# A change to a kernel

A Trainium2 kernel in Tile for eight cores. Each change is traced through the code before it is run; then its result is given, and at the end why.

## The inputs

From the reference program:

~~~python
D_MODEL = 1024
BATCH = 1
SEQ = 1024
DEPTH = 1
CHUNK = 64
MIX_WIDTH = D_MODEL
POOL_WIDTH = MIX_WIDTH // 2
POOL_WINDOWS = (2, 4, 8, 16)
POOL_GROUPS = len(POOL_WINDOWS)
POOL_GROUP_DIM = POOL_WIDTH // POOL_GROUPS
HGRN_WIDTH = MIX_WIDTH - POOL_WIDTH
HGRN_EXPAND = 128
HGRN_HEADS = HGRN_WIDTH // HGRN_EXPAND
HGRN_DK = HGRN_EXPAND
HGRN_DV = HGRN_WIDTH // HGRN_HEADS
IN_COLS = POOL_WIDTH + 4 * HGRN_WIDTH
D_FF = 2816
CONV_WIDTH = 3
LN_EPS = 1e-5
RMS_EPS = 1e-6
ALPHA = (2.0 * DEPTH) ** 0.25
BETA = (8.0 * DEPTH) ** -0.25
kernel_name = "hymba_pool_hgrn2_deepnorm_block"
_first_inputs = setup_float32
_narrow_inputs = setup_float32
~~~

The reference program's inputs, by name, type and shape, before any split over the cores:

~~~text
x: bfloat16 [1, 1024, 1024]
w_in: bfloat16 [1, 1024, 2560]
pool_w: bfloat16 [1, 4, 128, 128]
pool_scale: bfloat16 [1, 512]
hgrn_lb: bfloat16 [2, 512]
hgrn_gnorm: bfloat16 [1, 128]
w_out: bfloat16 [1, 1024, 1024]
ln1_g: bfloat16 [1, 1024]
ln1_b: bfloat16 [1, 1024]
w_up: bfloat16 [1, 1024, 5632]
conv_w: bfloat16 [1, 3, 5632]
conv_b: bfloat16 [1, 5632]
w_down: bfloat16 [1, 2816, 1024]
ln2_g: bfloat16 [1, 1024]
ln2_b: bfloat16 [1, 1024]
~~~

## The kernel

This version passes the check below. Lines that stand in the diff are not repeated here, as marked.

~~~python
import numpy as np
import ml_dtypes
from concourse import mybir
import concourse.bass as bass
from concourse.kernels.custom_comms.mesh import tile_mesh_allgather_device, tile_mesh_alltoall_device
A = mybir.ActivationFunctionType
O = mybir.AluOpType
BF = mybir.dt.bfloat16
F32 = mybir.dt.float32
U16 = mybir.dt.uint16
ds = bass.ds
G8 = [list(range(8))]
ALPHA = 2.0 ** 0.25
WINDOWS = (2, 4, 8, 16)
NLEV = 5
FLOOR = 1.2e-7
def input_shard_spec():
    return {}
def _global_consts():
    t = np.arange(128)
    tau = t[:, None]
    tt = t[None, :]
# ... lines 23 to 30 stand in the diff
        r = s0 + H - 1
        mats.append(np.where(tt > r, span(r, tt), span(tt, r)))
# ... lines 33 to 43 stand in the diff
    for c in range(8):
        h, j = c // 2, c % 2
        w = WINDOWS[h]
        tau, tt = t[:, None], t[None, :]
        band = ((tau <= tt) & (tau > tt - w)).astype(np.float32)
        diag = band / w - np.eye(128)
        first = band / np.minimum(tt + 1, w) - np.eye(128)
        cross = ((tau - 128) > tt - w).astype(np.float32) / w
        halo = np.zeros((128, 128), np.float32)
        halo[:16] = cross[112:]
        out[c, :, 0:128] = first if j == 0 else diag
        out[c, :, 128:256] = diag
        out[c, :, 256:384] = cross
        out[c, :, 384:512] = 0.0 if j == 0 else halo
        out[c, :, 512:640] = halo
    return out.astype(ml_dtypes.bfloat16)
def _flags():
    f = np.zeros((8, 128, 2), np.float32)
    for c in range(8):
        f[c, :, 0] = c % 2
    return f
def kernel(tc, ins, outs):
    nc = tc.nc
    V, S, G, T = nc.vector, nc.scalar, nc.gpsimd, nc.tensor
    D = nc.sync
    pid = nc.partition_id()
    h = nc.snap(pid // 2)
    j = nc.snap(pid % 2)
    x, w_in = ins["x"], ins["w_in"]
    gc_d = nc.inline_tensor(_global_consts(), name="gconst")
    cc_d = nc.inline_tensor(_core_consts(), name="cconst")
    fl_d = nc.inline_tensor(_flags(), name="fconst")
    from contextlib import ExitStack
    with ExitStack() as es:
# ... lines 78 to 110 stand in the diff
        S.dma_start(out=prm[3:4, :], in_=ins["pool_scale"][:, ds(h * 128, 128)])
# ... lines 112 to 153 stand in the diff
            n = 128 if m < 2 else 96
            T.transpose(pp[0:n, 16 + 8 * m:24 + 8 * m], cw[:, 128 * m:128 * m + n], ident[0:8, 0:8])
        prmT = cp.tile([128, 40], F32, name="prmT")
        V.memset(prmT[:], 0.0)
        V.tensor_copy(out=prmT[:, 0:12], in_=pp[:, 0:12])
        V.tensor_copy(out=prmT[:, 16:32], in_=pp[:, 16:32])
        V.tensor_copy(out=prmT[0:96, 32:40], in_=pp[0:96, 32:40])
# ... lines 161 to 288 stand in the diff
            V.tensor_tensor(out=x8k[:], in0=kT[:], in1=E[:, 0, 256:512], op=O.mult)
            lev = [(x8k, x8q)]
            for li, H in enumerate((8, 16, 32, 64)):
                X = wp.tile([128, 256], BF, name=f"X{H}", bufs=1)
                Ev = E[:, 1 + li // 2, 256 * (li % 2):256 * (li % 2) + 256].rearrange("p (n s i) -> p n s i", s=2, i=H)
                Xv = X[:].rearrange("p (n s i) -> p n s i", s=2, i=H)
                V.tensor_tensor(out=Xv[:, :, 0], in0=kT[:].rearrange("p (n s i) -> p n s i", s=2, i=H)[:, :, 0], in1=Ev[:, :, 0], op=O.mult)
                V.tensor_tensor(out=Xv[:, :, 1], in0=q2[:].rearrange("p (n s i) -> p n s i", s=2, i=H)[:, :, 1], in1=Ev[:, :, 1], op=O.mult)
                lev.append((X, X))
            qP = wp.tile([128, 256], BF, name="qP", bufs=1)
            V.tensor_tensor(out=qP[:], in0=q2[:], in1=E[:, 3, 0:256], op=O.mult)
            kS = wp.tile([128, 128], BF, name="kS", bufs=1)
# ... lines 301 to 306 stand in the diff
                pl = ps.tile([128, 2, 128], F32, name="pl", tag="s1", bufs=4)
                a_, b_ = lev[l]
                for b in range(2):
                    T.matmul(pl[:, b], lhsT=a_[:, 128 * b:128 * b + 128], rhs=b_[:, 128 * b:128 * b + 128], start=True, stop=True)
                V.copy_predicated(out=P[:], mask=mask(l), data=pl[:])
            p2 = ps.tile([128, 128], F32, name="p2", tag="s1", bufs=4)
# ... lines 313 to 318 stand in the diff
            T.matmul(pd[:, 1], lhsT=xp[:, 1], rhs=ccst[:, 128:256], start=True, stop=False)
            T.matmul(pd[:, 1], lhsT=xp[:, 0], rhs=ccst[:, 256:384], start=False, stop=True)
            dT = wp.tile([128, 2, 128], BF, name="dT", bufs=1)
            S.copy(out=dT[:], in_=pd[:])
            py = ps.tile([128, 256], F32, name="py", tag="s1", bufs=4)
            T.matmul(py[:], lhsT=pw[:], rhs=dT[:].rearrange("p b t -> p (b t)"), start=True, stop=True)
            ysend = wp.tile([128, 8, 2, 64], BF, name="ysend")
# ... lines 326 to 331 stand in the diff
            sin = wp.tile([128, 128], BF, name="sin")
            dd = wp.tile([128, 1], F32, name="dd")
            if w == 0:
                V.tensor_scalar(out=sin[:], in0=s0, scalar1=flg[:, 0:1], scalar2=None, op0=O.mult)
                V.tensor_tensor(out=dd[:], in0=sv2[:, 1, 128:129], in1=sv2[:, 1, 129:130], op=O.add)
                ss = wp.tile([128, 128], F32, name="ss")
                V.scalar_tensor_tensor(out=ss[:], in0=s0, scalar=dd[:], in1=s1, op0=O.mult, op1=O.add)
                st_state["S"] = ss
            else:
                ss = st_state["S"]
                V.scalar_tensor_tensor(out=dd[:], in0=sv2[:, 0, 128:129], scalar=-1.0, in1=sv2[:, 0, 129:130], op0=O.add, op1=O.add)
                t1 = wp.tile([128, 128], F32, name="t1s", bufs=1)
                V.scalar_tensor_tensor(out=t1[:], in0=ss[:], scalar=dd[:], in1=s0, op0=O.mult, op1=O.add)
                V.scalar_tensor_tensor(out=sin[:], in0=t1[:], scalar=flg[:, 0:1], in1=ss[:], op0=O.mult, op1=O.add)
            po = ps.tile([128, 256], F32, name="po", tag="s1", bufs=4)
            T.matmul(po[:, 0:128], lhsT=v[:, 0], rhs=P[:, 0], start=True, stop=False)
            T.matmul(po[:, 0:128], lhsT=sin[:], rhs=qP[:, 0:128], start=False, stop=True)
            T.matmul(po[:, 128:256], lhsT=v[:, 1], rhs=P[:, 1], start=True, stop=False)
            T.matmul(po[:, 128:256], lhsT=v[:, 0], rhs=P2[:], start=False, stop=False)
            T.matmul(po[:, 128:256], lhsT=sin[:], rhs=qt[:], start=False, stop=True)
            o2 = wp.tile([128, 256], BF, name="o2", bufs=1)
            S.activation(out=o2[:], in_=po[:], func=A.Square)
            pm = ps.tile([128, 256], F32, name="pm", tag="s1", bufs=4)
            T.matmul(pm[:], lhsT=ones_m, rhs=o2[:], start=True, stop=True)
            lr = wp.tile([128, 256], F32, name="lr", bufs=1)
            S.activation(out=lr[:], in_=pm[:], func=A.Ln, scale=1.0 / 128, bias=eps[:, 0:1])
            rs = wp.tile([128, 256], F32, name="rs", bufs=1)
            S.activation(out=rs[:], in_=lr[:], func=A.Exp, scale=-0.5)
            t2 = wp.tile([128, 256], BF, name="t2", bufs=1)
            V.tensor_tensor(out=t2[:], in0=po[:], in1=rs[:], op=O.mult)
# ... lines 362 to 375 stand in the diff
            V.tensor_tensor(out=q[:, 0:2], in0=pr[:, 0], in1=pr[:, 1], op=O.add)
            V.tensor_tensor(out=q[:, 2:3], in0=pr[:, 0, 0:1], in1=pr[:, 1, 0:1], op=O.subtract)
# ... lines 378 to 397 stand in the diff
                T.transpose(pz[:, k], zn[:, 128 * k:128 * k + 128], ident)
            for k in range(4):
                V.tensor_scalar(out=hs[:, k], in0=pz[:, k], scalar1=prmT[:, 4 + k:5 + k], scalar2=prmT[:, 8 + k:9 + k], op0=O.mult, op1=O.add)
            hT = wp.tile([128, 8, 4, 128], BF, name="hT", tag="big8")
            tile_mesh_allgather_device(tc, hT[:].rearrange("p r k t -> p r (k t)"), hs[:].rearrange("p k t -> p (k t)"), "R p f -> S p R f", replica_groups=G8, stream="h")
            hr = wp.tile([128, 512], BF, name="hr", bufs=1)
# ... lines 404 to 418 stand in the diff
                        c_, k = kt // 4, kt % 4
                        rhs = hT[:, :, k, :].rearrange("p (b c) (j i) -> p c j b i", c=2, j=2)[:, c_]
                        T.matmul(pu[:n, :], lhsT=w_up[:, part, kt, 128 * m:128 * m + n], rhs=rhs, start=kt == 0, stop=kt == 7)
                    u = wp.tile([128, 514], BF, name="u", bufs=3)
                    if w == 0:
                        G.memset(u[:n, 0:2], 0.0)
                    else:
                        G.tensor_copy(out=u[:n, 0:2], in_=tails[m, part][:n, :])
                    S.copy(out=u[:n, 2:514], in_=pu[:n, :])
                    if w == 0:
                        tl = cp.tile([128, 2], BF, name=f"tl{m}{part}")
                        G.tensor_copy(out=tl[:n, :], in_=u[:n, 512:514])
                        tails[m, part] = tl
# ... lines 432 to 464 stand in the diff
            V.tensor_tensor(out=ob[:], in0=o1[:], in1=rowB[:, 3], op=O.add)
            oall = wp.tile([128, 8, 512], BF, name="oall", tag="big8")
            tile_mesh_allgather_device(tc, oall[:], ob[:], "R p f -> S p R f", replica_groups=G8, stream="o")
# ... lines 468 to 478 stand in the diff
~~~

## The check

Each version is built for the chip and then run in the instruction-level simulator with its race detector on. The run must end, and the outputs must be finite and agree with the reference within bounds. A version can fail by a data race, a semaphore race, a deadlock, NaN or inf, wrong values, a read of memory that it has not written, or a refusal by the build. The simulator fills memory that was never written with NaN and refuses most reads of bytes that still belong to an earlier tile. Tile gives a tile its slot at its first write; tiles of one tag take their slots in the order in which the code first writes them, while other ready work may be reordered; a deadlock over slots is found when the kernel is built.

## Change 1, to the kernel above

~~~diff
--- before.py
+++ after.py
@@ -23,8 +23,7 @@
     def span(lo, hi):
         return ((tau > lo) & (tau <= hi)).astype(np.float32)
     r8 = (tt // 8) * 8 + 3
-    a8 = span(r8, tt) - span(tt, r8)
-    mats = [a8, -a8]
+    mats = [np.eye(128, dtype=np.float32), span(r8, tt) - span(tt, r8)]
     masks = [((tau // 8 == tt // 8) & (tau <= tt)).astype(np.float32)]
     for H in (8, 16, 32, 64):
         s0 = (tt // (2 * H)) * 2 * H
@@ -33,11 +32,8 @@
         masks.append(((tau >= s0) & (tau <= r) & (tt > r)).astype(np.float32))
     mats.append((tau <= tt).astype(np.float32))
     mats.append((tau > tt).astype(np.float32))
-    mats.append(np.ones((128, 128), np.float32))
-    mats.append(np.eye(128, dtype=np.float32))
-    mats.append((tau > tt).T.astype(np.float32).T)
     return np.concatenate(mats + masks, axis=1).astype(ml_dtypes.bfloat16)
-NMAT = 11
+NMAT = 8
 def _core_consts():
     out = np.zeros((8, 128, 5 * 128), np.float32)
     t = np.arange(128)
@@ -78,33 +74,32 @@
         cp = es.enter_context(tc.sbuf_pool(name="cp", bufs=1))
         wp = es.enter_context(tc.sbuf_pool(name="wp", bufs=2))
         ps = es.enter_context(tc.psum_pool(name="ps", bufs=1))
-        xin, xh = [], []
-        def load_x(w):
-            a = cp.tile([128, 2, 1024], BF, name=f"xin{w}")
-            D.dma_start(out=a[:], in_=x[0, ds(j * 256 + 512 * w, 256), :].rearrange("(b p) d -> p b d", p=128))
-            b = cp.tile([16, 1024], BF, name=f"xh{w}")
-            off = j * 240 if w == 0 else j * 256 + 496
-            D.dma_start(out=b[:], in_=x[0, ds(off, 16), :])
-            xin.append(a)
-            xh.append(b)
-        wi = {}
-        def load_win(nm, base, dst=None):
-            t_ = cp.tile([128, 8, 128], BF, name=f"w_{nm}") if dst is None else dst
-            ap = t_[:] if dst is None else dst
-            D.dma_start(out=ap, in_=w_in[0].rearrange("(k p) n -> p k n", p=128)[:, :, ds(h * 128 + base, 128)])
-            wi[nm] = t_
+        xin = [cp.tile([128, 2, 1024], BF, name=f"xin{w}") for w in range(2)]
+        xh = [cp.tile([16, 1024], BF, name=f"xh{w}") for w in range(2)]
         gcst = cp.tile([128, (NMAT + NLEV) * 128], BF, name="gcst")
+        w_f = cp.tile([128, 8, 128], BF, name="w_f")
+        w_qg = cp.tile([128, 8, 256], BF, name="w_qg")
         w_ix = cp.tile([128, 8, 256], BF, name="w_ix")
-        load_x(0)
-        load_win("f", 1024)
-        D.dma_start(out=gcst[:], in_=gc_d[:, :])
-        load_win("q", 512)
-        load_win("i", 1536, w_ix[:, :, 0:128])
-        load_win("xp", 0, w_ix[:, :, 128:256])
-        load_win("g", 2048)
-        flg = cp.tile([128, 2], F32, name="flg")
         lbB = cp.tile([128, 2, 128], BF, name="lbB")
         prm = cp.tile([12, 128], BF, name="prm")
+        flg = cp.tile([128, 2], F32, name="flg")
+        ccst = cp.tile([128, 5 * 128], BF, name="ccst")
+        pw = cp.tile([128, 128], BF, name="pw")
+        cw = cp.tile([8, 352], BF, name="cw")
+        w_out = cp.tile([128, 8, 512], BF, name="w_outt")
+        xres = cp.tile([128, 2, 512], BF, name="xres")
+        w_up = cp.tile([128, 2, 8, 352], BF, name="w_upt")
+        rowB = cp.tile([128, 4, 512], BF, name="rowB")
+        w_dn = cp.tile([128, 8, 3, 512], BF, name="w_dnt")
+        wiv = w_in[0].rearrange("(k p) n -> p k n", p=128)
+        def load_win(dst, base):
+            D.dma_start(out=dst, in_=wiv[:, :, ds(h * 128 + base, 128)])
+        def load_x(w):
+            off = j * 240 if w == 0 else j * 256 + 496
+            for b in range(2):
+                D.dma_start(out=xin[w][:, b], in_=x[0, ds(j * 256 + 512 * w + 128 * b, 128), :])
+            D.dma_start(out=xh[w][:], in_=x[0, ds(off, 16), :])
+        S.dma_start(out=gcst[:, 0:128], in_=gc_d[:, 0:128])
         S.dma_start(out=lbB[:], in_=ins["hgrn_lb"][:, ds(h * 128, 128)].unsqueeze(0).to_broadcast([128, 2, 128]))
         S.dma_start(out=prm[0:2, :], in_=ins["hgrn_lb"][:, ds(h * 128, 128)])
         S.dma_start(out=prm[2:3, :], in_=ins["hgrn_gnorm"][:, :])
@@ -112,42 +107,54 @@
         S.dma_start(out=prm[4:8, :], in_=ins["ln1_g"][0, ds(j * 512, 512)].rearrange("(k p) -> k p", p=128))
         S.dma_start(out=prm[8:12, :], in_=ins["ln1_b"][0, ds(j * 512, 512)].rearrange("(k p) -> k p", p=128))
         S.dma_start(out=flg[:], in_=fl_d[ds(pid, 1), :, :].rearrange("o p f -> (o p) f"))
-        ccst = cp.tile([128, 5 * 128], BF, name="ccst")
-        S.dma_start(out=ccst[:], in_=cc_d[ds(pid, 1), :, :].rearrange("o p f -> (o p) f"))
-        pw = cp.tile([128, 128], BF, name="pw")
-        S.dma_start(out=pw[:], in_=ins["pool_w"][0, ds(h, 1), :, :].rearrange("o p f -> (o p) f"))
-        cw = cp.tile([8, 352], BF, name="cw")
+        load_x(0)
+        load_win(w_f[:], 1024)
+        load_win(w_qg[:, :, 0:128], 512)
+        D.dma_start(out=gcst[:, 128:], in_=gc_d[:, 128:])
+        load_win(w_ix[:, :, 0:128], 1536)
+        load_win(w_qg[:, :, 128:256], 2048)
+        load_win(w_ix[:, :, 128:256], 0)
+        D.dma_start(out=ccst[:], in_=cc_d[ds(pid, 1), :, :].rearrange("o p f -> (o p) f"))
+        D.dma_start(out=pw[:], in_=ins["pool_w"][0, ds(h, 1), :, :].rearrange("o p f -> (o p) f"))
+        load_x(1)
         for part in range(2):
-            S.dma_start(out=cw[4 * part:4 * part + 3, :], in_=ins["conv_w"][0, :, ds(pid * 352 + 2816 * part, 352)])
-            S.dma_start(out=cw[4 * part + 3:4 * part + 4, :], in_=ins["conv_b"][:, ds(pid * 352 + 2816 * part, 352)])
-        load_x(1)
-        w_out = cp.tile([128, 8, 512], BF, name="w_outt")
-        D.dma_start(out=w_out[:], in_=ins["w_out"][0].rearrange("(k p) n -> p k n", p=128)[:, :, ds(j * 512, 512)])
-        xres = cp.tile([128, 2, 512], BF, name="xres")
+            D.dma_start(out=cw[4 * part:4 * part + 3, :], in_=ins["conv_w"][0, :, ds(pid * 352 + 2816 * part, 352)])
+            D.dma_start(out=cw[4 * part + 3:4 * part + 4, :], in_=ins["conv_b"][:, ds(pid * 352 + 2816 * part, 352)])
+        bulk = []
+        def bulk_load(out, in_, lag=2):
+            i_ = D.dma_start(out=out, in_=in_)
+            if len(bulk) >= lag:
+                tc.add_manual_dep(i_.ins, bulk[-lag].ins.name, mybir.DependencyInfo(mybir.DependencyClass.Sync, mybir.DependencyReason.DATA), reason="pace bulk loads")
+            bulk.append(i_)
+        wov = ins["w_out"][0].rearrange("(k p) n -> p k n", p=128)
+        for k in range(0, 8, 4):
+            bulk_load(w_out[:, k:k + 4], wov[:, k:k + 4, ds(j * 512, 512)])
         for w in range(2):
             for jj in range(2):
-                D.dma_start(out=xres[64 * jj:64 * jj + 64, w, :], in_=x[0, ds(h * 64 + 512 * w + 256 * jj, 64), ds(j * 512, 512)])
-        w_up = cp.tile([128, 2, 8, 352], BF, name="w_upt")
-        for part in range(2):
-            D.dma_start(out=w_up[:, part], in_=ins["w_up"][0].rearrange("(k p) n -> p k n", p=128)[:, :, ds(pid * 352 + 2816 * part, 352)])
-        rowB = cp.tile([128, 4, 512], BF, name="rowB")
+                bulk_load(xres[64 * jj:64 * jj + 64, w, :], x[0, ds(h * 64 + 512 * w + 256 * jj, 64), ds(j * 512, 512)])
+        wuv = ins["w_up"][0].rearrange("(k p) n -> p k n", p=128)
+        for k in range(0, 8, 4):
+            for part in range(2):
+                bulk_load(w_up[:, part, k:k + 4], wuv[:, k:k + 4, ds(pid * 352 + 2816 * part, 352)])
         for k, nm in enumerate(("ln1_g", "ln1_b", "ln2_g", "ln2_b")):
-            D.dma_start(out=rowB[:, k, :], in_=ins[nm][:, ds(j * 512, 512)].to_broadcast([128, 512]))
-        w_dn = cp.tile([128, 8, 3, 512], BF, name="w_dnt")
+            bulk_load(rowB[:, k, :], ins[nm][:, ds(j * 512, 512)].to_broadcast([128, 512]))
         wdv = ins["w_down"][0].rearrange("(r f) n -> f r n", f=352)
-        for m in range(3):
-            n = 128 if m < 2 else 96
-            D.dma_start(out=w_dn[:n, :, m, :], in_=wdv[128 * m:128 * m + n, :, ds(j * 512, 512)])
+        for r in range(0, 8, 4):
+            for m in range(3):
+                n = 128 if m < 2 else 96
+                bulk_load(w_dn[:n, r:r + 4, m, :], wdv[128 * m:128 * m + n, r:r + 4, ds(j * 512, 512)])
         def mat(k, n=1):
             return gcst[:, k * 128:(k + n) * 128]
-        ident = mat(9)
-        ones_m = mat(8)
+        ident = mat(0)
+        ones_t = cp.tile([128, 128], BF, name="ones_t")
+        V.memset(ones_t[:], 1.0)
+        ones_m = ones_t[:]
         def mask(l):
             return gcst[:, (NMAT + l) * 128:(NMAT + l + 1) * 128].bitcast(U16).unsqueeze(1).to_broadcast([128, 2, 128])
         eps = cp.tile([128, 3], F32, name="eps")
         V.memset(eps[:, 0:1], 1e-6)
         V.memset(eps[:, 1:2], 1e-5)
-        S.preload_act_table_set("gelu_apprx_tanh_and_others")
+        S.preload_act_table_set("natural_log_exp_and_others")
         pp = ps.tile([128, 64], BF, name="pp", tag="m", bufs=1)
         T.transpose(pp[:, 0:12], prm[:, :], ident[0:12, 0:12])
         for m in range(3):
@@ -161,128 +168,145 @@
         def cvp(m, part, k):
             n = 128 if m < 2 else 96
             return prmT[0:n, 16 + 8 * m + 4 * part + k:16 + 8 * m + 4 * part + k + 1]
-        a2 = cp.tile([128, 4], F32, name="a2")
-        V.tensor_tensor(out=a2[:, 0:1], in0=prmT[:, 0:1], in1=prmT[:, 1:2], op=O.subtract)
-        S.activation(out=a2[:, 1:2], in_=a2[:, 0:1], func=A.Tanh, scale=0.5)
-        V.tensor_scalar(out=a2[:, 2:3], in0=a2[:, 1:2], scalar1=-0.25, scalar2=0.25, op0=O.mult, op1=O.add)
-        V.tensor_scalar(out=a2[:, 3:4], in0=a2[:, 1:2], scalar1=0.25, scalar2=-0.25, op0=O.mult, op1=O.add)
-        a2B = cp.tile([128, 4, 128], F32, name="a2B")
-        V.tensor_tensor(out=a2B[:, 0], in0=lbB[:, 0], in1=lbB[:, 1], op=O.subtract)
-        S.activation(out=a2B[:, 1], in_=a2B[:, 0], func=A.Tanh, scale=0.5)
-        V.tensor_scalar(out=a2B[:, 2], in0=a2B[:, 1], scalar1=-0.25, scalar2=0.25, op0=O.mult, op1=O.add)
-        V.tensor_scalar(out=a2B[:, 3], in0=a2B[:, 1], scalar1=0.25, scalar2=0.75 + FLOOR, op0=O.mult, op1=O.add)
-        gn = cp.tile([128, 1], F32, name="gn")
-        V.tensor_scalar(out=gn[:], in0=prmT[:, 2:3], scalar1=0.5, scalar2=None, op0=O.mult)
+        lq = cp.tile([128, 6], F32, name="lq")
+        V.tensor_tensor(out=lq[:, 0:1], in0=prmT[:, 0:1], in1=prmT[:, 1:2], op=O.subtract)
+        V.tensor_scalar(out=lq[:, 1:2], in0=lq[:, 0:1], scalar1=40.0, scalar2=None, op0=O.min)
+        S.activation(out=lq[:, 2:3], in_=lq[:, 1:2], func=A.Exp)
+        S.activation(out=lq[:, 3:4], in_=lq[:, 2:3], func=A.Ln, bias=1.0)
+        V.tensor_scalar(out=lq[:, 4:5], in0=lq[:, 3:4], scalar1=-1.0, scalar2=None, op0=O.mult)
+        l1mlb = lq[:, 4:5]
+        lr_ = cp.tile([128, 4, 128], F32, name="lrow")
+        lbr = cp.tile([128, 2, 128], F32, name="lbr")
+        V.tensor_tensor(out=lr_[:, 0], in0=lbB[:, 1], in1=lbB[:, 0], op=O.subtract)
+        V.tensor_scalar(out=lr_[:, 1], in0=lr_[:, 0], scalar1=40.0, scalar2=None, op0=O.min)
+        S.activation(out=lr_[:, 2], in_=lr_[:, 1], func=A.Exp)
+        S.activation(out=lr_[:, 3], in_=lr_[:, 2], func=A.Ln, bias=1.0)
+        S.activation(out=lbr[:, 0], in_=lr_[:, 3], func=A.Exp, scale=-1.0)
+        lw_ = cp.tile([128, 3, 128], F32, name="lw_")
+        V.tensor_scalar(out=lw_[:, 0], in0=lr_[:, 0], scalar1=-1.0, scalar2=40.0, op0=O.mult, op1=O.min)
+        S.activation(out=lw_[:, 1], in_=lw_[:, 0], func=A.Exp)
+        S.activation(out=lw_[:, 2], in_=lw_[:, 1], func=A.Ln, bias=1.0)
+        S.activation(out=lbr[:, 1], in_=lw_[:, 2], func=A.Exp, scale=-1.0)
+        lbRow, omlRow = lbr[:, 0], lbr[:, 1]
         def bc2(ap):
             return ap.unsqueeze(1).to_broadcast([128, 2, 128])
         st_state = {}
-        def stage1(w):
+        def stage1(w, res):
             xT = wp.tile([128, 8, 272], BF, name="xT")
+            pts = []
             for b in range(2):
                 pt = ps.tile([128, 8, 128], BF, name="pt", tag="s1", bufs=4)
                 for k in range(8):
                     T.transpose(pt[:, k, :], xin[w][:, b, 128 * k:128 * k + 128], ident)
                 V.tensor_copy(out=xT[:, 0:4, 16 + 128 * b:144 + 128 * b], in_=pt[:, 0:4])
                 S.copy(out=xT[:, 4:8, 16 + 128 * b:144 + 128 * b], in_=pt[:, 4:8])
+            pf = ps.tile([128, 2, 128], F32, name="pf", tag="s1", bufs=4)
+            for b in range(2):
+                for k in range(8):
+                    T.matmul(pf[:, b], lhsT=xT[:, k, 16 + 128 * b:144 + 128 * b], rhs=w_f[:, k], start=k == 0, stop=k == 7)
+            fc = wp.tile([128, 2, 128], F32, name="fc", bufs=1)
+            V.tensor_scalar(out=fc[:], in0=pf[:], scalar1=-40.0, scalar2=None, op0=O.max)
+            e1 = wp.tile([128, 2, 128], F32, name="e1", bufs=1)
+            S.activation(out=e1[:], in_=fc[:], func=A.Exp, scale=-1.0)
+            L1 = wp.tile([128, 2, 128], F32, name="L1", bufs=1)
+            S.activation(out=L1[:], in_=e1[:], func=A.Ln, bias=1.0)
+            le = wp.tile([128, 2, 128], F32, name="le", bufs=1)
+            V.tensor_tensor(out=le[:], in0=e1[:], in1=bc2(lbRow), op=O.mult)
+            L2 = le
+            S.activation(out=L2[:], in_=le[:], func=A.Ln, bias=1.0)
+            sn = wp.tile([128, 2, 128], F32, name="sn", bufs=1)
+            G.tensor_tensor(out=sn[:], in0=fc[:], in1=L1[:], op=O.add)
+            lh = wp.tile([128, 2, 128], BF, name="lh", bufs=1)
+            V.tensor_tensor(out=lh[:], in0=L2[:], in1=L1[:], op=O.subtract)
+            yield
+            pfT = ps.tile([128, 256], F32, name="pfT", tag="s1", bufs=4)
+            for k in range(8):
+                T.matmul(pfT[:], lhsT=w_f[:, k], rhs=xT[:, k, 16:272], start=k == 0, stop=k == 7)
+            fcT = wp.tile([128, 256], F32, name="fcT", bufs=1)
+            V.tensor_scalar(out=fcT[:], in0=pfT[:], scalar1=-40.0, scalar2=None, op0=O.max)
+            pqg = ps.tile([128, 2, 256], F32, name="pqg", tag="s1", bufs=4)
+            for z in range(2):
+                for k in range(8):
+                    T.matmul(pqg[:, z], lhsT=w_qg[:, k, 128 * z:128 * z + 128], rhs=xT[:, k, 16:272], start=k == 0, stop=k == 7)
+            eT = wp.tile([128, 256], F32, name="eT", bufs=1)
+            S.activation(out=eT[:], in_=fcT[:], func=A.Exp, scale=-1.0)
+            LT = eT
+            S.activation(out=LT[:], in_=eT[:], func=A.Ln, bias=1.0)
+            sT = wp.tile([128, 256], F32, name="sT", bufs=1)
+            G.tensor_tensor(out=sT[:], in0=fcT[:], in1=LT[:], op=O.add)
+            kT = wp.tile([128, 256], BF, name="kT", bufs=1)
+            S.activation(out=kT[:], in_=sT[:], func=A.Exp, scale=-1.0, bias=l1mlb)
+            qc = wp.tile([128, 512], F32, name="qc", bufs=1)
+            V.tensor_scalar(out=qc[:], in0=pqg[:].rearrange("p z t -> p (z t)"), scalar1=-40.0, scalar2=None, op0=O.max)
+            S.activation(out=qc[:], in_=qc[:], func=A.Exp, scale=-1.0)
+            S.activation(out=qc[:], in_=qc[:], func=A.Ln, bias=1.0)
+            S.activation(out=qc[:], in_=qc[:], func=A.Exp, scale=-1.0)
+            qs = qc[:].rearrange("p (z t) -> p z t", z=2)
+            q2 = wp.tile([128, 256], BF, name="q2", bufs=1)
+            V.tensor_tensor(out=q2[:], in0=pqg[:, 0], in1=qs[:, 0], op=O.mult)
+            gate = wp.tile([128, 256], BF, name="gate")
+            V.scalar_tensor_tensor(out=gate[:], in0=pqg[:, 1], scalar=prmT[:, 2:3], in1=qs[:, 1], op0=O.mult, op1=O.mult)
+            yield
             pth = ps.tile([128, 8, 16], BF, name="pth", tag="s1", bufs=4)
             for k in range(8):
                 T.transpose(pth[:, k, :], xh[w][:, 128 * k:128 * k + 128], ident[0:16, 0:16])
             V.tensor_copy(out=xT[:, :, 0:16], in_=pth[:])
-            pf = ps.tile([128, 2, 128], F32, name="pf", tag="s1", bufs=4)
-            for b in range(2):
-                for k in range(8):
-                    T.matmul(pf[:, b], lhsT=xT[:, k, 16 + 128 * b:144 + 128 * b], rhs=wi["f"][:, k], start=k == 0, stop=k == 7)
-            tf = wp.tile([128, 2, 128], F32, name="tf", bufs=1)
-            S.activation(out=tf[:], in_=pf[:], func=A.Tanh, scale=0.5)
-            def projT(nm):
-                p = ps.tile([128, 256], F32, name="pT", tag="s1", bufs=4)
-                for k in range(8):
-                    T.matmul(p[:], lhsT=wi[nm][:, k], rhs=xT[:, k, 16:272], start=k == 0, stop=k == 7)
-                return p
-            pfT = projT("f")
-            tfT = wp.tile([128, 256], F32, name="tfT", bufs=1)
-            S.activation(out=tfT[:], in_=pfT[:], func=A.Tanh, scale=0.5)
-            kT = wp.tile([128, 256], BF, name="kT", bufs=1)
-            V.tensor_scalar(out=kT[:], in0=tfT[:], scalar1=a2[:, 3:4], scalar2=a2[:, 2:3], op0=O.mult, op1=O.add)
-            mf = wp.tile([128, 2, 128], F32, name="mf", bufs=1)
-            V.tensor_tensor(out=mf[:], in0=tf[:], in1=bc2(a2B[:, 2]), op=O.mult)
-            fg = wp.tile([128, 2, 128], F32, name="fg", bufs=1)
-            V.tensor_tensor(out=fg[:], in0=mf[:], in1=bc2(a2B[:, 3]), op=O.add)
-            kn = wp.tile([128, 2, 128], F32, name="kn", bufs=1)
-            G.tensor_tensor(out=kn[:], in0=bc2(a2B[:, 2]), in1=mf[:], op=O.subtract)
-            pqT = projT("q")
-            tq = wp.tile([128, 256], F32, name="tq", bufs=1)
-            S.activation(out=tq[:], in_=pqT[:], func=A.Tanh, scale=0.5)
-            q2 = wp.tile([128, 256], BF, name="q2", bufs=1)
-            V.scalar_tensor_tensor(out=q2[:], in0=tq[:], scalar=1.0, in1=pqT[:], op0=O.add, op1=O.mult)
-            pgT = projT("g")
-            tg = wp.tile([128, 256], F32, name="tg", bufs=1)
-            S.activation(out=tg[:], in_=pgT[:], func=A.Tanh, scale=0.5)
-            gg = wp.tile([128, 256], F32, name="gg", bufs=1)
-            V.scalar_tensor_tensor(out=gg[:], in0=tg[:], scalar=1.0, in1=pgT[:], op0=O.add, op1=O.mult)
-            gate = wp.tile([128, 256], BF, name="gate")
-            G.tensor_scalar(out=gate[:], in0=gg[:], scalar1=gn[:], scalar2=None, op0=O.mult)
             pix = ps.tile([128, 2, 256], F32, name="pix", tag="s1", bufs=4)
-            for b in range(2):
-                for k in range(8):
-                    T.matmul(pix[:, b], lhsT=xT[:, k, 16 + 128 * b:144 + 128 * b], rhs=w_ix[:, k], start=k == 0, stop=k == 7)
-            v = wp.tile([128, 2, 128], BF, name="v", bufs=1)
-            S.activation(out=v[:], in_=pix[:, :, 0:128], func=A.Copy, scale=0.5)
-            xp = wp.tile([128, 2, 128], BF, name="xp", bufs=1)
-            S.copy(out=xp[:], in_=pix[:, :, 128:256])
+            for z in range(2):
+                for b in range(2):
+                    for k in range(8):
+                        T.matmul(pix[:, z, 128 * b:128 * b + 128], lhsT=xT[:, k, 16 + 128 * b:144 + 128 * b], rhs=w_ix[:, k, 128 * z:128 * z + 128], start=k == 0, stop=k == 7)
+            vx = wp.tile([128, 4, 128], BF, name="vx", bufs=1)
+            V.tensor_copy(out=vx[:].rearrange("p a b -> p (a b)"), in_=pix[:].rearrange("p a b -> p (a b)"))
+            v, xp = vx[:, 0:2], vx[:, 2:4]
             pxh = ps.tile([16, 128], F32, name="pxh", tag="s1", bufs=4)
             for k in range(8):
                 T.matmul(pxh[:], lhsT=xT[:, k, 0:16], rhs=w_ix[:, k, 128:256], start=k == 0, stop=k == 7)
             xph = wp.tile([16, 128], BF, name="xph")
-            S.copy(out=xph[:], in_=pxh[:])
-            lf = wp.tile([128, 2, 128], F32, name="lf", bufs=1)
-            S.preload_act_table_set("natural_log_exp_and_others")
-            S.activation(out=lf[:], in_=fg[:], func=A.Ln)
-            lh = wp.tile([128, 2, 128], BF, name="lh", bufs=1)
-            V.tensor_copy(out=lh[:], in_=lf[:])
-            ll = wp.tile([128, 2, 128], BF, name="ll", bufs=1)
-            V.tensor_tensor(out=ll[:], in0=lf[:], in1=lh[:], op=O.subtract)
-            E = wp.tile([128, 4, 512], BF, name="E", bufs=1)
-            for bank in range(4):
-                pe = ps.tile([128, 2, 2, 128], F32, name="pe", tag="s1", bufs=4)
-                if bank < 3:
-                    for b in range(2):
-                        for z, l in enumerate((lh, ll)):
-                            T.matmul(pe[:, :, b, :], lhsT=l[:, b], rhs=mat(2 * bank, 2).rearrange("p (l t) -> p l t", l=2), start=z == 0, stop=z == 1)
-                else:
-                    for b in range(2):
-                        for z, l in enumerate((lh, ll)):
-                            T.matmul(pe[:, 0, b, :], lhsT=l[:, b], rhs=mat(6), start=z == 0, stop=z == 1)
-                    for z, l in enumerate((lh, ll)):
-                        T.matmul(pe[:, 1, 0, :], lhsT=l[:, 0], rhs=mat(7), start=z == 0, stop=z == 1)
-                    for z, l in enumerate((lh, ll)):
-                        T.matmul(pe[:, 1, 1, :], lhsT=l[:, 1], rhs=mat(6), start=z == 0, stop=False)
-                    for z, l in enumerate((lh, ll)):
-                        T.matmul(pe[:, 1, 1, :], lhsT=l[:, 0], rhs=ones_m, start=False, stop=z == 1)
-                S.activation(out=E[:, bank], in_=pe[:].rearrange("p l b t -> p (l b t)"), func=A.Exp)
-                if bank == 3:
-                    snd = wp.tile([128, 130], BF, name="snd")
-                    dt_ = wp.tile([128, 1], F32, name="dt_")
-                    S.activation(out=dt_[:], in_=pe[:, 1, 1, 127:128], func=A.Exp)
-                    V.tensor_copy(out=snd[:, 128:129], in_=dt_[:])
-                    V.tensor_tensor(out=snd[:, 129:130], in0=dt_[:], in1=snd[:, 128:129], op=O.subtract)
+            V.tensor_copy(out=xph[:], in_=pxh[:])
             pn = ps.tile([128, 2, 128], F32, name="pn", tag="s1", bufs=4)
-            for z, l in enumerate((lh, ll)):
-                T.matmul(pn[:, 0], lhsT=mat(10), rhs=l[:, 0], start=z == 0, stop=False)
-            for z, l in enumerate((lh, ll)):
-                T.matmul(pn[:, 0], lhsT=ones_m, rhs=l[:, 1], start=False, stop=z == 1)
-            for z, l in enumerate((lh, ll)):
-                T.matmul(pn[:, 1], lhsT=mat(10), rhs=l[:, 1], start=z == 0, stop=z == 1)
-            en = wp.tile([128, 2, 128], F32, name="en", bufs=1)
-            S.activation(out=en[:], in_=pn[:], func=A.Exp)
+            T.matmul(pn[:, 0], lhsT=mat(7), rhs=lh[:, 0], start=True, stop=False)
+            T.matmul(pn[:, 0], lhsT=ones_m, rhs=lh[:, 1], start=False, stop=True)
+            T.matmul(pn[:, 1], lhsT=mat(7), rhs=lh[:, 1], start=True, stop=True)
+            pd1 = ps.tile([128, 2], F32, name="pd1", tag="s1", bufs=4)
+            T.matmul(pd1[:, 0:1], lhsT=lh[:, 0], rhs=ones_t[:, 0:1], start=True, stop=False)
+            T.matmul(pd1[:, 0:1], lhsT=lh[:, 1], rhs=ones_t[:, 0:1], start=False, stop=True)
+            dn = wp.tile([128, 2, 128], F32, name="dn", bufs=1)
+            V.tensor_tensor(out=dn[:], in0=pn[:], in1=sn[:], op=O.subtract)
+            en = dn
+            S.activation(out=en[:], in_=dn[:], func=A.Exp)
             kh = wp.tile([128, 2, 128], BF, name="kh", bufs=1)
-            V.tensor_tensor(out=kh[:], in0=kn[:], in1=en[:], op=O.mult)
+            V.tensor_tensor(out=kh[:], in0=en[:], in1=bc2(omlRow), op=O.mult)
+            snd = wp.tile([128, 130], BF, name="snd")
+            dt_ = wp.tile([128, 1], F32, name="dt_")
+            S.activation(out=dt_[:], in_=pd1[:, 0:1], func=A.Exp)
+            V.tensor_copy(out=snd[:, 128:129], in_=dt_[:])
+            V.tensor_tensor(out=snd[:, 129:130], in0=dt_[:], in1=snd[:, 128:129], op=O.subtract)
             pS = ps.tile([128, 128], F32, name="pS", tag="s1", bufs=4)
             for b in range(2):
                 T.matmul(pS[:], lhsT=kh[:, b], rhs=v[:, b], start=b == 0, stop=b == 1)
             V.tensor_copy(out=snd[:, 0:128], in_=pS[:])
             srv = wp.tile([128, 8, 130], BF, name="srv")
             tile_mesh_allgather_device(tc, srv[:], snd[:], "R p f -> S p R f", replica_groups=G8, stream="st")
+            yield
+            E = wp.tile([128, 4, 512], BF, name="E", bufs=1)
+            pe = ps.tile([128, 2, 128], F32, name="pe", tag="s1", bufs=4)
+            for b in range(2):
+                T.matmul(pe[:, b, :], lhsT=lh[:, b], rhs=mat(1), start=True, stop=True)
+            S.activation(out=E[:, 0, 0:256], in_=pe[:].rearrange("p b t -> p (b t)"), func=A.Exp)
+            S.activation(out=E[:, 0, 256:512], in_=pe[:].rearrange("p b t -> p (b t)"), func=A.Exp, scale=-1.0)
+            for bank in range(1, 4):
+                pe = ps.tile([128, 2, 2, 128], F32, name="pe", tag="s1", bufs=4)
+                if bank < 3:
+                    for b in range(2):
+                        T.matmul(pe[:, :, b, :], lhsT=lh[:, b], rhs=mat(2 * bank, 2).rearrange("p (l t) -> p l t", l=2), start=True, stop=True)
+                else:
+                    for b in range(2):
+                        T.matmul(pe[:, 0, b, :], lhsT=lh[:, b], rhs=mat(6), start=True, stop=True)
+                    T.matmul(pe[:, 1, 0, :], lhsT=lh[:, 0], rhs=mat(7), start=True, stop=True)
+                    T.matmul(pe[:, 1, 1, :], lhsT=lh[:, 1], rhs=mat(6), start=True, stop=False)
+                    T.matmul(pe[:, 1, 1, :], lhsT=lh[:, 0], rhs=ones_m, start=False, stop=True)
+                S.activation(out=E[:, bank], in_=pe[:].rearrange("p l b t -> p (l b t)"), func=A.Exp)
             x8q = wp.tile([128, 256], BF, name="x8q", bufs=1)
             V.tensor_tensor(out=x8q[:], in0=q2[:], in1=E[:, 0, 0:256], op=O.mult)
             x8k = wp.tile([128, 256], BF, name="x8k", bufs=1)
@@ -301,6 +325,7 @@
             V.tensor_tensor(out=kS[:], in0=kT[:, 0:128], in1=E[:, 3, 256:384], op=O.mult)
             qt = wp.tile([128, 128], BF, name="qt", bufs=1)
             V.tensor_tensor(out=qt[:], in0=q2[:, 128:256], in1=E[:, 3, 384:512], op=O.mult)
+            yield
             P = wp.tile([128, 2, 128], BF, name="P")
             G.memset(P[:], 0.0)
             for l in range(NLEV):
@@ -313,6 +338,7 @@
             T.matmul(p2[:], lhsT=kS[:], rhs=qP[:, 128:256], start=True, stop=True)
             P2 = wp.tile([128, 128], BF, name="P2", bufs=1)
             S.copy(out=P2[:], in_=p2[:])
+            yield
             pd = ps.tile([128, 2, 128], F32, name="pd", tag="s1", bufs=4)
             T.matmul(pd[:, 0], lhsT=xp[:, 0], rhs=ccst[:, 0:128] if w == 0 else ccst[:, 128:256], start=True, stop=False)
             T.matmul(pd[:, 0], lhsT=xph[:], rhs=ccst[0:16, 384:512] if w == 0 else ccst[0:16, 512:640], start=False, stop=True)
@@ -326,6 +352,7 @@
             def dup(ap):
                 return ap.rearrange("p (b i) -> p b i", b=4).unsqueeze(2).to_broadcast([128, 4, 2, 64])
             V.tensor_scalar(out=ysend[:, :, 0, :].rearrange("p (b c) i -> p b c i", c=2), in0=dup(py[:]), scalar1=prmT[:, 3:4], scalar2=None, op0=O.mult)
+            yield
             sv2 = wp.tile([128, 2, 130], BF, name="sv2")
             V.tensor_copy(out=sv2[:], in_=srv[:, ds(2 * h, 2), :])
             s0, s1 = sv2[:, 0, 0:128], sv2[:, 1, 0:128]
@@ -362,14 +389,16 @@
             V.tensor_tensor(out=ysend[:, :, 1, :].rearrange("p (b c) i -> p b c i", c=2), in0=dup(t2[:]), in1=dup(gate[:]), op=O.mult)
             yrv = wp.tile([128, 2, 8, 64], BF, name="yrv")
             tile_mesh_alltoall_device(tc, yrv[:], ysend[:], "R p S a i -> S p a R i", replica_groups=G8, stream="y")
-            return yrv
-        def norm(z, nm):
+            res["y", w] = yrv
+            yield
+        def norm(z, nm, res):
             bs = wp.tile([128, 6], F32, name=f"bs{nm}")
             V.bn_stats(out=bs[:], in_=z[:])
             sv = wp.tile([128, 2], F32, name=f"sv{nm}")
             V.bn_aggr(out=sv[:], in_=bs[:])
             sr = wp.tile([128, 8, 2], F32, name=f"sr{nm}")
             tile_mesh_allgather_device(tc, sr[:], sv[:], "R p f -> S p R f", replica_groups=G8, stream="n")
+            yield
             pr = wp.tile([128, 2, 2], F32, name=f"pr{nm}")
             V.tensor_copy(out=pr[:], in_=sr[:, ds(2 * h, 2), :])
             q = wp.tile([128, 8], F32, name=f"nq{nm}")
@@ -378,20 +407,22 @@
             V.tensor_tensor(out=q[:, 3:4], in0=q[:, 2:3], in1=q[:, 2:3], op=O.mult)
             V.scalar_tensor_tensor(out=q[:, 4:5], in0=q[:, 3:4], scalar=0.5, in1=q[:, 1:2], op0=O.mult, op1=O.add)
             V.tensor_scalar(out=q[:, 5:6], in0=q[:, 0:1], scalar1=0.5, scalar2=None, op0=O.mult)
-            S.preload_act_table_set("natural_log_exp_and_others")
             S.activation(out=q[:, 6:7], in_=q[:, 4:5], func=A.Ln, scale=0.5, bias=eps[:, 1:2])
             S.activation(out=q[:, 7:8], in_=q[:, 6:7], func=A.Exp, scale=-0.5)
             zn = wp.tile([128, 512], BF, name=f"zn{nm}")
             V.tensor_scalar(out=zn[:], in0=z[:], scalar1=q[:, 5:6], scalar2=q[:, 7:8], op0=O.subtract, op1=O.mult)
-            return zn
-        def stage2(w, yrv):
+            res[0] = zn
+        def stage2(w, res):
+            yrv = res["y", w]
             px = ps.tile([128, 512], F32, name="px", tag="m", bufs=1)
             for a in range(2):
                 for hh in range(4):
                     T.matmul(px[:], lhsT=yrv[:, a, 2 * hh:2 * hh + 2, :].rearrange("p r i -> p (r i)"), rhs=w_out[:, 4 * a + hh, :], start=a + hh == 0, stop=a * 4 + hh == 7)
-            z = wp.tile([128, 512], F32, name="z")
+            z = wp.tile([128, 512], F32, name="z", bufs=1)
             V.scalar_tensor_tensor(out=z[:], in0=xres[:, w, :], scalar=ALPHA, in1=px[:], op0=O.mult, op1=O.add)
-            zn = norm(z, "1")
+            r_ = {}
+            yield from norm(z, "1", r_)
+            zn = r_[0]
             hs = wp.tile([128, 4, 128], BF, name="hs")
             pz = ps.tile([128, 4, 128], BF, name="pz", tag="m", bufs=1)
             for k in range(4):
@@ -404,15 +435,18 @@
             G.tensor_tensor(out=hr[:], in0=zn[:], in1=rowB[:, 0], op=O.mult)
             hr2 = wp.tile([128, 512], F32, name="hr2")
             G.tensor_tensor(out=hr2[:], in0=hr[:], in1=rowB[:, 1], op=O.add)
-            return hT, hr2
+            res["h", w] = hT
+            res["r", w] = hr2
+            yield
         tails = {}
-        def stage3(w, hT):
+        def stage3(w, res):
+            hT = res["h", w]
             asend = wp.tile([128, 8, 3, 128], BF, name="asend", bufs=1)
             if True:
                 G.memset(asend[96:128, :, 2, :], 0.0)
+            accs = {}
             for m in range(3):
                 n = 128 if m < 2 else 96
-                acc = []
                 for part in range(2):
                     pu = ps.tile([128, 512], F32, name="pu", tag="u", bufs=3)
                     for kt in range(8):
@@ -432,33 +466,41 @@
                     m2 = wp.tile([128, 512], BF, name="m2")
                     S.activation(out=m2[:n, :], in_=pu[:n, :], func=A.Identity, scale=cvp(m, part, 2), bias=cvp(m, part, 3))
                     m0 = wp.tile([128, 512], BF, name="m0")
-                    G.tensor_scalar(out=m0[:n, :], in0=u[:n, 0:512], scalar1=cvp(m, part, 0), scalar2=None, op0=O.mult)
+                    (G if part == 1 else V).tensor_scalar(out=m0[:n, :], in0=u[:n, 0:512], scalar1=cvp(m, part, 0), scalar2=None, op0=O.mult)
                     m1 = wp.tile([128, 512], BF, name="m1")
                     V.tensor_scalar(out=m1[:n, :], in0=u[:n, 1:513], scalar1=cvp(m, part, 1), scalar2=None, op0=O.mult)
                     s_ = wp.tile([128, 512], BF, name="s_")
                     V.tensor_tensor(out=s_[:n, :], in0=m2[:n, :], in1=m1[:n, :], op=O.add)
-                    ac = wp.tile([128, 512], BF, name=f"ac{part}")
+                    ac = wp.tile([128, 512], BF, name=f"ac{part}", bufs=3)
                     V.tensor_tensor(out=ac[:n, :], in0=s_[:n, :], in1=m0[:n, :], op=O.add)
-                    acc.append(ac)
+                    accs[m, part] = ac
+                    yield
+            for m in range(3):
+                n = 128 if m < 2 else 96
                 ga = wp.tile([128, 512], BF, name="ga")
-                S.activation(out=ga[:n, :], in_=acc[0][:n, :], func=A.Gelu_apprx_tanh)
+                S.activation(out=ga[:n, :], in_=accs[m, 0][:n, :], func=A.Gelu_apprx_tanh)
                 for jj in range(2):
                     o_ = asend[:n, :, m, 64 * jj:64 * jj + 64].rearrange("p (b c) i -> p b c i", c=2)
                     def dp(t_):
                         return t_[:n, 256 * jj:256 * jj + 256].rearrange("p (b i) -> p b i", b=4).unsqueeze(2).to_broadcast([n, 4, 2, 64])
-                    V.tensor_tensor(out=o_, in0=dp(ga), in1=dp(acc[1]), op=O.mult)
+                    V.tensor_tensor(out=o_, in0=dp(ga), in1=dp(accs[m, 1]), op=O.mult)
+                yield
             arv = wp.tile([128, 8, 3, 128], BF, name="arv")
             tile_mesh_alltoall_device(tc, arv[:].rearrange("p r m t -> p r (m t)"), asend[:].rearrange("p r m t -> p r (m t)"), replica_groups=G8, stream="a")
-            return arv
-        def stage4(w, arv, hr2):
+            res["a", w] = arv
+            yield
+        def stage4(w, res):
+            arv, hr2 = res["a", w], res["r", w]
             pz2 = ps.tile([128, 512], F32, name="pz2", tag="m", bufs=1)
             for R in range(8):
                 for m in range(3):
                     n = 128 if m < 2 else 96
                     T.matmul(pz2[:], lhsT=arv[:n, R, m, :], rhs=w_dn[:n, R, m, :], start=R + m == 0, stop=R == 7 and m == 2)
-            z2 = wp.tile([128, 512], F32, name="z2")
+            z2 = wp.tile([128, 512], F32, name="z2", bufs=1)
             V.scalar_tensor_tensor(out=z2[:], in0=hr2[:], scalar=ALPHA, in1=pz2[:], op0=O.mult, op1=O.add)
-            zn2 = norm(z2, "2")
+            r_ = {}
+            yield from norm(z2, "2", r_)
+            zn2 = r_[0]
             o1 = wp.tile([128, 512], BF, name="o1", bufs=1)
             V.tensor_tensor(out=o1[:], in0=zn2[:], in1=rowB[:, 2], op=O.mult)
             ob = wp.tile([128, 512], BF, name="ob")
@@ -468,11 +510,35 @@
             for jj in range(2):
                 dst = outs[0][0, 512 * w + 256 * jj:512 * w + 256 * jj + 256, :].rearrange("(b i) (c n) -> i b c n", b=4, c=2)
                 D.dma_start(out=dst, in_=oall[64 * jj:64 * jj + 64].rearrange("p (b c) n -> p b c n", c=2))
-        y0 = stage1(0)
-        y1 = stage1(1)
-        h0, r0 = stage2(0, y0)
-        h1, r1 = stage2(1, y1)
-        a0 = stage3(0, h0)
-        a1 = stage3(1, h1)
-        stage4(0, a0, r0)
-        stage4(1, a1, r1)
+            yield
+        res = {}
+        gens = {}
+        stages = {1: stage1, 2: stage2, 3: stage3, 4: stage4}
+        def adv(st, w, n=1):
+            if (st, w) not in gens:
+                gens[st, w] = stages[st](w, res)
+            for _ in range(n):
+                next(gens[st, w], None)
+        E_ = mybir.EngineType
+        with tc.manual_schedule(engines={E_.PE, E_.Activation, E_.DVE}):
+            adv(1, 0, 4)
+            adv(1, 1, 1)
+            adv(1, 0, 2)
+            adv(1, 1, 1)
+            adv(1, 0, 9)
+            adv(1, 1, 2)
+            adv(2, 0, 1)
+            adv(1, 1, 2)
+            adv(2, 0, 9)
+            adv(1, 1, 9)
+            adv(3, 0, 1)
+            adv(2, 1, 1)
+            adv(3, 0, 2)
+            adv(2, 1, 9)
+            adv(3, 0, 9)
+            adv(3, 1, 9)
+            adv(4, 0, 1)
+            adv(3, 1, 9)
+            adv(4, 1, 1)
+            adv(4, 0, 9)
+            adv(4, 1, 9)
~~~

### Trace

1. The hunks, in order.
 - Constants: the matrices go from 11 to 8, and `NMAT = 8`.
 - Loads: weights are regrouped into `w_f`, `w_qg` and `w_ix`; `gcst` is loaded by two DMAs; `bulk_load` chains DMAs with a lag of 2.
 - Setup: `ones_t` comes from a memset; the activation table set is preloaded once; the `lq`, `lr_`, `lbr` and `lw_` tiles use Exp and Ln in place of Tanh.
 - `stage1` becomes a generator of seven segments, gates are computed in logs, and `lh` stands alone without `ll`.
 - `norm` yields after its allgather. `stage2`, `stage3` and `stage4` are generators. `z` and `z2` get `bufs=1`; `ac0` and `ac1` get `bufs=3`.
 - The tail interleaves the generators with `adv` under `tc.manual_schedule(engines={E_.PE, E_.Activation, E_.DVE})`.

2. Constant indices. `mats` holds eye (0), a8 (1), four level spans (2 to 5), `tau <= tt` (6) and `tau > tt` (7), which is 8 matrices. Bank 0 reads `mat(1)`, bank 1 `mat(2, 2)`, bank 2 `mat(4, 2)`, bank 3 `mat(6)` and `mat(7)`. The old `mat(10)` was `(tau > tt).T.T`, equal to the present `mat(7)`. The negated a8 is replaced by `scale=-1.0` on the same `pe`. The masks start at `NMAT + l`, after both `gcst` pieces, columns 0 to 127 and 128 onward, have been written.

3. Gate algebra. With e = exp(-f), lb + (1-lb)·sigmoid(f) is (1 + lb·e)/(1 + e), so its log is `L2` minus `L1`. `lbRow` is exp(-ln(1+exp(b1-b0))), the sigmoid of b0-b1; `omlRow` is one minus that. `kT` is exp(-(f + ln(1+e)) + `l1mlb`), which is (1-lb)·sigmoid(-f). The former 0.5 factors on `v` and in `gn` go together with the former tanh forms of q and gate. The values agree apart from the rounding of `lh` to bf16, formerly compensated by `ll`. That rounding may cost accuracy, and the size of the bound is not printed.

4. PSUM. Tag `s1` holds 4 slots, `u` 3 and `m` 1, eight banks in all. `pqg` is 2·256·4 = 2048 bytes, one bank; so are `pix` and `pe`. Is an accumulation group broken by another's `start=True`? In `pn`, the `[:, 0]` group finishes before `[:, 1]` starts; in `pqg` and `pix` each group finishes its eight k steps before the next. The Trainium skill's PSUM page says that a `first_mm` clears bits and not data, so finished columns keep their sums. `gate` and `q2` each take one tensor from PSUM and the other from SBUF, which is legal for VectorE. The GpSimd operations `sn` and `sT` read only SBUF tiles.

5. `stage1` slots, single-buffered tiles. Segments are: 1 to `lh`, 2 to `gate`, 3 to the state allgather, 4 to `qt`, 5 to `P2`, 6 to `ysend`, 7 to the alltoall. `adv(1, 0, 4)` reads window 0's `lh` for the last time in segment 4, and only then does `adv(1, 1, 1)` write the next `lh`. After window 0's segments 5 and 6, `adv(1, 1, 1)` writes `kT` and `q2`, last read in segment 4. `adv(1, 0, 9)` runs segment 7, reading `v`, `qP`, `qt` and `P2`; `adv(1, 1, 2)` then rewrites `vx`, `E`, `qP` and `qt`. Every reuse follows the last reader in the traced order.

6. `stage2` with `z`, `bufs=1`. `adv(2, 0, 1)` writes `z` and stops inside `norm`. `adv(2, 0, 9)` finishes it, including `V.tensor_scalar(out=zn[:], in0=z[:], ...)`. `adv(2, 1, 1)` writes the second `z` later. Slot 0 is free by then.

7. `stage3`. There are six yields in the part loop, three in the gelu loop and one at the end. Window 0 gets 1 + 2 + 9 advances, enough for all ten segments, before `adv(3, 1, 9)`. Three `ac0` and three `ac1` tiles are live at most, which `bufs=3` holds. `asend` for window 1 follows window 0's alltoall. `adv(3, 1, 9)` stops after nine; the second one sends the alltoall, before `adv(4, 1, 1)` reads `res["a", 1]`.

8. `stage4` with `z2`, `bufs=1`. The final calls are `adv(4, 0, 1)`, `adv(3, 1, 9)`, `adv(4, 1, 1)`, `adv(4, 0, 9)`, `adv(4, 1, 9)`.
 - `adv(4, 0, 1)`: `z2 = wp.tile([128, 512], F32, name="z2", bufs=1)`, written by `V.scalar_tensor_tensor(out=z2[:], ...)`; `bn_stats` reads it; the allgather is issued; `norm` yields.
 - `adv(4, 1, 1)`: the second `z2`, same tag, is first written by the same VectorE line.
 - `adv(4, 0, 9)`: only now does window 0's `V.tensor_scalar(out=zn[:], in0=z[:], ...)` appear, with `z` being window 0's `z2`.

 Can the second write get a slot? The tag has one, and its release depends on all accessors of window 0's `z2`, the late `tensor_scalar` among them.

9. Could VectorE run that `tensor_scalar` earlier? Both instructions are VectorE's, and `E_.DVE` is in the `manual_schedule` set, whose plain purpose is to keep those engines in the written order; its body is not printed. In that order the second `z2` write stands ahead of the `tensor_scalar` that frees its slot. The write waits for the release, the release waits for the read, and the read stands behind the write on the same queue. No GpSimd or DMA freedom breaks this, since no accessor in the cycle runs there. With the earlier default of two slots the write would have had slot 1.

10. Remaining places. `pz2` (tag `m`) is consumed by the `z2` write in the same segment, so it adds no further cycle. The `norm` tiles `bs2`, `sv2`, `sr2`, `pr2`, `nq2` and `zn2` have two slots from `wp`. `bulk_load` makes each DMA depend on one issued two earlier, a backward edge only.

11. Forecast. The bf16 rounding of `lh` is a possible loss of accuracy that would show only after a run. The `z2` cycle is certain once VectorE keeps the written order, and slot deadlocks are found at build, so it should be met first. The forecast is a deadlock over the single `z2` slot.

Verdict before the run: it deadlocks (chance of passing: 5 in 100).

### Result

The version deadlocked.

~~~text
concourse.bass_interp.DeadlockException: Deadlock detected!
Tile z2_1325 (needed by I-1326, InstTensorScalarPtr from kernel.py::500) is waiting for a slot of tag 'z2' (without tag= or offset=, a tile's tag is its name) of pool 'wp' (bufs=1); all of that tag's slots are held by z2_1280.
If the tiles on a line above must be live at the same time, raise bufs= for their tag or give some of them another tag.
Core 0, ins I-1328, InstBNStats from kernel.py::396 deadlocked waiting for instruction I-1326, InstTensorScalarPtr from kernel.py::500 to complete in instruction I-1328
Core 0, ins I-1330, InstBNStatsAggregate from kernel.py::398 deadlocked waiting for instruction I-1328, InstBNStats from kernel.py::396 to complete in instruction I-1330
Core 0, ins I-1336, InstRemoteDMABroadcastHostgenTriggerAnt from custom_comms/mesh.py::144 deadlocked waiting for instruction I-1330, InstBNStatsAggregate from kernel.py::398 to complete in instruction I-1336
Core 0, ins I-1337, InstRemoteWaitInc from custom_comms/mesh.py::156 deadlocked waiting for instruction I-1336, InstRemoteDMABroadcastHostgenTriggerAnt from custom_comms/mesh.py::144 to complete in instruction I-1337
Core 0, ins I-1339, InstTensorCopy from kernel.py::403 deadlocked waiting for instruction I-1330, InstBNStatsAggregate from kernel.py::398 to start in instruction I-1339
Core 0, ins I-1341, InstTensorTensor from kernel.py::405 deadlocked waiting for instruction I-1339, InstTensorCopy from kernel.py::403 to complete in instruction I-1341
Core 0, ins I-1342, InstTensorTensor from kernel.py::406 deadlocked waiting for instruction I-1339, InstTensorCopy from kernel.py::403 to complete in instruction I-1342
Core 0, ins I-1342, InstTensorTensor from kernel.py::406 deadlocked waiting for instruction I-1341, InstTensorTensor from kernel.py::405 to start in instruction I-1342
[cut]
~~~

## Trying a fix

Steps 8 and 9 found this cycle: `z2_1280` is window 0's tile, `z2_1325` window 1's, and I-1326 the latter's first write. The message is cut. Two slots are needed; pooling `z` and `z2` under one tag supplies them without another 2 KiB, keeping the interleave.

~~~diff
--- before.py
+++ after.py
@@ -419,5 +419,5 @@
                 for hh in range(4):
                     T.matmul(px[:], lhsT=yrv[:, a, 2 * hh:2 * hh + 2, :].rearrange("p r i -> p (r i)"), rhs=w_out[:, 4 * a + hh, :], start=a + hh == 0, stop=a * 4 + hh == 7)
-            z = wp.tile([128, 512], F32, name="z", bufs=1)
+            z = wp.tile([128, 512], F32, name="z", tag="z", bufs=2)
             V.scalar_tensor_tensor(out=z[:], in0=xres[:, w, :], scalar=ALPHA, in1=px[:], op0=O.mult, op1=O.add)
             r_ = {}
@@ -497,5 +497,5 @@
                     n = 128 if m < 2 else 96
                     T.matmul(pz2[:], lhsT=arv[:n, R, m, :], rhs=w_dn[:n, R, m, :], start=R + m == 0, stop=R == 7 and m == 2)
-            z2 = wp.tile([128, 512], F32, name="z2", bufs=1)
+            z2 = wp.tile([128, 512], F32, name="z2", tag="z", bufs=2)
             V.scalar_tensor_tensor(out=z2[:], in0=hr2[:], scalar=ALPHA, in1=pz2[:], op0=O.mult, op1=O.add)
             r_ = {}
~~~

The shared tag serves `z` 0, `z` 1, `z2` 0 and `z2` 1 in that order. Both `z` tiles have their last read before `adv(4, 0, 1)`, so two slots are free for the two `z2` tiles. The total stays at 4 KiB per partition, where a third slot might overflow SBUF. The remaining risks are a fault that the build deadlock hid, such as a race, and the bf16 rounding of `lh` without `ll`. Chance of passing: 77 in 100.

The patched version passed the check.

The run confirms that two slots under the shared tag `z` let the build finish and the check pass, with the rounding of `lh` kept; it was not run on a chip. "Two slots are needed" holds only for the printed order: with `adv(4, 0, 9)` ahead of `adv(4, 1, 1)`, one would do. The patch cures the fault, keeps every `adv` call and gives up no overlap in that order. Whether a third slot would overflow SBUF was not tested.

## Why change 1 failed

A tile takes its slot at its first write and frees it after its last accessor, so where both run on one engine in a fixed order, as they do here, that last accessor must be written ahead of the write that reuses the slot. The slot rule is Tile's, and `manual_schedule` fixes VectorE's order here. Before change 1, `z2` had the two slots of `wp`'s default, and each `stage4` call ran to its end before the next began.

On a chip. The build stops while the instructions are being ordered, so no program exists and nothing reaches a chip.

The trace in hindsight. Step 3 claims too much in saying that the values agree apart from the rounding of `lh`: the change also drops the `FLOOR` term and clamps inputs at -40 or 40, though neither bears on this result. Step 8 decided it, by setting the `adv` calls in order against the one slot, and step 9 closed the cycle.

Step 9 rested on the unprinted body of `manual_schedule`, and said so. I-1339, by its place in the source likely window 0's `pr` copy, waits for I-1330 "to start", which supports that reading. The wait of window 0's `tensor_scalar` itself is not among the printed lines; it follows from the code.

The doubt about `lh` alone in bf16 is settled for this check: the patched version keeps that rounding and stays within the bounds. Step 6 cleared `z` with one slot. Both of its tiles are finished before `adv(4, 0, 1)`, and this is also why `z2` can use the slots of `z` in the patched version.

To carry over. When generators interleave two windows under a fixed engine order, check each tile that lives across a `yield` against the slots of its tag. Its last access must not stand behind the first write that needs its slot, either in the order of one fixed engine or through a chain of waits. With one slot, that write is the first write of the next tile of the tag.
